# A change to a kernel

A Trainium2 kernel in Tile for eight cores. Each change is traced through the code before it is run; then its result is given, and at the end why.

## The inputs

From the reference program:

~~~python
D_MODEL = 1024
BATCH = 1
SEQ = 1024
DEPTH = 2
HEAD_DIM = 64
N_HEADS_GDN = D_MODEL // 2 // HEAD_DIM
N_HEADS_RWKV = D_MODEL // 2 // HEAD_DIM
W_GDN = N_HEADS_GDN * HEAD_DIM
W_RWKV = N_HEADS_RWKV * HEAD_DIM
CONV_WIDTH = 4
GDN_CHUNK = 64
RWKV_DECAY_LORA = 64
RWKV_ICLR_LORA = 64
RWKV_GATE_LORA = 128
RWKV_GN_EPS = 64e-5
RWKV_IN = 3 * W_RWKV + RWKV_DECAY_LORA + RWKV_ICLR_LORA + RWKV_GATE_LORA
AB_IN = 4 * W_GDN + 2 * N_HEADS_GDN + RWKV_IN
AB_SPLITS = [3 * W_GDN, 4 * W_GDN, 4 * W_GDN + N_HEADS_GDN, 4 * W_GDN + 2 * N_HEADS_GDN]
RWKV_SPLITS = [W_RWKV, 2 * W_RWKV, 3 * W_RWKV, 3 * W_RWKV + RWKV_DECAY_LORA,
               3 * W_RWKV + RWKV_DECAY_LORA + RWKV_ICLR_LORA]
N_HEADS_RET = 8
RET_KEY_DIM = D_MODEL // N_HEADS_RET
RET_VAL_DIM = 2 * RET_KEY_DIM
W_RET_V = N_HEADS_RET * RET_VAL_DIM
RET_IN = 2 * D_MODEL + 2 * W_RET_V
RET_SPLITS = [D_MODEL, 2 * D_MODEL, 2 * D_MODEL + W_RET_V]
RET_CHUNK = 128
RET_GN_EPS = 1e-6
D_FF = 4 * D_MODEL
~~~

The reference program's inputs, by name, type and shape, before any split over the cores:

~~~text
x: bfloat16 [1, 1024, 1024]
norm_mix_pre: bfloat16 [2, 1024]
norm_mix_post: bfloat16 [2, 1024]
norm_mlp_pre: bfloat16 [2, 1024]
norm_mlp_post: bfloat16 [2, 1024]
mlp_w_up: bfloat16 [2, 1024, 4096]
mlp_w_down: bfloat16 [2, 4096, 1024]
ab_w_in: bfloat16 [1, 1024, 3856]
gdn_conv_w: bfloat16 [1, 4, 1536]
gdn_a_log: bfloat16 [1, 8]
gdn_dt_bias: bfloat16 [1, 8]
gdn_norm_w: bfloat16 [1, 64]
rwkv_mu: bfloat16 [1, 1792]
rwkv_w0: bfloat16 [1, 512]
rwkv_w2: bfloat16 [1, 64, 512]
rwkv_a0: bfloat16 [1, 512]
rwkv_a2: bfloat16 [1, 64, 512]
rwkv_g2: bfloat16 [1, 128, 512]
rwkv_k_k: bfloat16 [1, 512]
rwkv_k_a: bfloat16 [1, 512]
rwkv_r_k: bfloat16 [1, 8, 64]
rwkv_ln_w: bfloat16 [1, 512]
rwkv_ln_b: bfloat16 [1, 512]
ab_w_out: bfloat16 [1, 1024, 1024]
ret_w_in: bfloat16 [1, 1024, 6144]
ret_gn_w: bfloat16 [1, 2048]
ret_w_out: bfloat16 [1, 2048, 1024]
~~~

## The kernel

This version passes the check below. Parts that the changes do not touch are left out, as marked.

~~~python
import numpy as np
import ml_dtypes
from concourse import mybir
import concourse.bass as bass
from concourse.kernels.custom_comms import mesh
from concourse.libnrt import PhysicalAddress, get_dma_mask_from_physical, logical_to_physical_core_id
F32 = mybir.dt.float32
BF = mybir.dt.bfloat16
A = mybir.AluOpType
AF = mybir.ActivationFunctionType
AX = mybir.AxisListType
GROUPS = [list(range(8))]
EM5 = float(np.exp(-0.5))
LVL = (1, 2, 4, 8, 16)
def input_shard_spec():
    c8 = ("core_a", "core_b", "hbm")
    return {
        "gdn_a_log": (None, c8),
        "gdn_dt_bias": (None, c8),
        "rwkv_k_k": (None, c8),
        "rwkv_k_a": (None, c8),
        "rwkv_r_k": (None, c8, None),
        "rwkv_ln_w": (None, c8),
        "rwkv_ln_b": (None, c8),
        "ret_gn_w": (None, c8),
    }
def _consts():
# ... lines 28 to 31 left out
    ident = np.eye(128)
# ... lines 33 to 40 left out
    for s in LVL:
        b = q // s
        m = (b[:, None] == b[None, :] + 1) & (b[:, None] % 2 == 1)
        bits["lv%d" % s] = np.tile(m.T, (4, 1))
    bits["blk"] = (i[:, None] // 32) == (i[None, :] // 32)
    bits["id32"] = np.tile(np.eye(32), (4, 1))
# ... lines 47 to 86 left out
def kernel(tc, ins, outs):
    nc = tc.nc
    V, S, G, PE = nc.vector, nc.scalar, nc.gpsimd, nc.tensor
# ... lines 90 to 94 left out
    TT, TS, STT, CP, MM = V.tensor_tensor, V.tensor_scalar, V.scalar_tensor_tensor, V.tensor_copy, PE.matmul
    GT = G.tensor_tensor
    DMA = nc.sync.dma_start
    def after(dma, inst):
        tc.add_manual_dep(dma.ins, inst.ins.name, mybir.DependencyInfo(mybir.DependencyClass.Sync, mybir.DependencyReason.DATA), reason="keep the queue free")
    NOSYNC = mybir.DependencyInfo(mybir.DependencyClass.NoSync, mybir.DependencyReason.DATA)
    def order(a, b):
        tc.add_manual_dep(a.ins, b.ins.name, NOSYNC, reason="issue order")
    tab_now, tab_users = [], []
    def ACT(out, in_, func, **kw):
        i = S.activation(out, in_, func, **kw)
        if func in (AF.Ln, AF.Exp, AF.Silu, AF.Tanh):
            if tab_now:
                tc.add_manual_dep(i.ins, tab_now[-1].ins.name, NOSYNC, reason="table set")
            tab_users.append(i)
        return i
    def table(name):
        p = S.preload_act_table_set(name)
        for u in tab_users:
            tc.add_manual_dep(p.ins, u.ins.name, NOSYNC, reason="table set")
        tab_users.clear()
        tab_now.append(p)
    LNEXP, SILU = "natural_log_exp_and_others", "silu_and_others"
    from contextlib import ExitStack
    with ExitStack() as es:
        CP_ = es.enter_context(tc.sbuf_pool(name="cst", bufs=1))
        RG = es.enter_context(tc.sbuf_pool(name="ring", bufs=6))
        psx = ExitStack()
        psp = [psx.enter_context(tc.psum_pool(name="ps0", bufs=2))]
        def ps32(tag="pa"):
            return psp[0].tile([128, 512], F32, tag=tag, name="L%d_" % __import__("sys")._getframe(1).f_lineno)
        def ps16(tag="pa"):
            return psp[0].tile([128, 1024], BF, tag=tag, name="L%d_" % __import__("sys")._getframe(1).f_lineno)
        cb = CP_.tile([128, cn["cb"].shape[1]], BF, name="cb")
        identt = CP_.tile([128, 128], BF, name="identt")
        ident = identt[:]
        def C(k):
            return cb[:, off[k][0]:off[k][1]]
        mh = CP_.tile([128, 16], F32, name="mh")
        G.memset(mh[:], -0.5)
        eps6 = CP_.tile([128, 1], F32, name="eps6")
        eps64 = CP_.tile([128, 1], F32, name="eps64")
# ... lines 137 to 139 left out
        xown = CP_.tile([128, 1024], BF, name="xown")
        wn = {}
        def bcrow(P, src, n, name, eng):
            t = P.tile([128, n], BF, name=name)
            eng.dma_start(out=t[:], in_=src.partition_broadcast(128))
            return t
        def ring(src, gate=None):
            t = RG.tile([128, 8, 1024], BF, tag="ring", name="rg")
            for h in range(2):
                d = DMA(out=t[:, h * 4:h * 4 + 4], in_=src[:, h * 4:h * 4 + 4, :])
                if gate is not None:
                    after(d, gate)
            return t
        def ring_up(layer, j, gate=None):
            return ring(ins["mlp_w_up"][layer].rearrange("(k p) f -> p k f", p=128)[:, :, j * 1024:(j + 1) * 1024], gate)
        def ring_down(layer, j, gate=None):
            return ring(ins["mlp_w_down"][layer, j * 1024:(j + 1) * 1024, :].rearrange("(i p) d -> p i d", p=128), gate)
        def rsq(P, ss, n, scale, eps):
            t = P.tile([128, n], F32, name="rsqa", bufs=2)
            TS(out=t[:], in0=ss, scalar1=scale, scalar2=eps, op0=A.mult, op1=A.add)
            r = P.tile([128, n], F32, name="rsqb", bufs=2)
            GT(out=r[:], in0=t[:], in1=mh[:, 0:n], op=A.pow)
            return r
        def rstd(P, ss, np_=128, n=1, scale=1.0 / 1024, eps=None, name="rst"):
            t = P.tile([128, n], F32, name=name + "a", bufs=2)
            ACT(t[0:np_], ss, AF.Ln, scale=scale, bias=(eps6 if eps is None else eps)[0:np_])
            o = P.tile([128, n], F32, name=name + "b", bufs=2)
            ACT(o[0:np_], t[0:np_], AF.Exp, scale=-0.5)
            return o
        def exchange(pairs, **kw):
            with tc.collective(replica_groups=GROUPS, shared_outs=[o for o, _ in pairs], sems=len(pairs)) as cc:
                incs = [cc.remote_dma_broadcast_einops(o, i, remote_sem=cc.sems[j], **kw) for j, (o, i) in enumerate(pairs)]
                for j, (o, _) in enumerate(pairs):
                    cc.wait_inc(cc.sems[j], incs[j], acquire=[o])
        def fl(t):
            return t.rearrange("p a b -> p (a b)")
        def warm(n, inst):
            p = ps32("pa")
            for i in range(n):
                order(PE.matmul(p[:], lhsT=ident, rhs=cb[:, 0:512], start=True, stop=True), inst)
        lastf = [None]
        def post(P, f, wpost, scl):
            ss = P.tile([128, 2], F32, name="jss")
            tmp = P.tile([128, 1024], F32, name="jtmp")
            for i in range(2):
                sq = P.tile([128, 512], BF, name="jsq", tag="jsc", bufs=2)
                ACT(sq[:], f[i][:], AF.Square, accum_out=ss[:, i:i + 1])
                if i == 0:
                    b2 = P.tile([128, 1], F32, name="jb2")
# ... lines 189 to 193 left out
            t = P.tile([128, 1], F32, name="jt")
            fac = P.tile([128, 1], F32, name="jfac")
# ... lines 196 to 201 left out
        def junction(P, f, wpost, hin, scl, wpre, fill=8):
# ... lines 203 to 205 left out
            h16 = P.tile([128, 1024], BF, name="h16")
            uo = P.tile([128, 8, 128], BF, name="juo")
# ... lines 208 to 210 left out
            for i in range(2):
                p = ps16("pa")
                for k in range(4):
                    lastf[0] = PE.transpose(p[:, k * 128:(k + 1) * 128], h16[:, (i * 4 + k) * 128:(i * 4 + k + 1) * 128], ident)
                if wpre is None:
                    (CP if i == 0 else S.copy)(fl(uo[:, i * 4:i * 4 + 4]), p[:, 0:512])
                else:
                    TT(out=uo[:, i * 4:i * 4 + 4], in0=p[:, 0:512].rearrange("p (a b) -> p a b", b=128),
                       in1=wpre[:, i * 4:i * 4 + 4].unsqueeze(2).to_broadcast([128, 4, 128]), op=A.mult)
# ... lines 220 to 222 left out
            sq = P.tile([128, 1024], BF, name="jsq2")
            s2 = P.tile([128, 1], F32, name="js2")
            ACT(sq[:], hbuf[:], AF.Square, accum_out=s2[:])
            ms = P.tile([128, 1], F32, name="jms")
            TS(out=ms[:], in0=s2[:], scalar1=1.0 / 1024, scalar2=1e-6, op0=A.mult, op1=A.add)
            inv = P.tile([128, 1], F32, name="jinv")
            V.reciprocal(out=inv[:], in_=ms[:])
            return uo, ms, inv
        def mlp_scale(P, inv):
            s2n = P.tile([128, 1], F32, name="s2n")
            TT(out=s2n[:], in0=inv[:], in1=inv[:], op=A.mult)
            TS(out=s2n[:], in0=s2n[:], scalar1=1.0 / 1024, scalar2=None, op0=A.mult)
            lns = P.tile([128, 1], F32, name="lns")
            ACT(lns[:], inv[:], AF.Ln)
            return s2n, lns
        def mlp(P, uo, ups, downs):
            hT = P.tile([128, 32, 128], BF, name="hT")
            for b in range(8):
                w = ups[b // 2]
                p = ps32("pa")
                for i in range(4):
                    fo = (b % 2) * 512 + i * 128
                    for k in range(8):
                        MM(p[:, i * 128:(i + 1) * 128], lhsT=w[:, k, fo:fo + 128], rhs=uo[:, k, :], start=(k == 0), stop=(k == 7))
                rl = P.tile([128, 512], BF, name="rl", bufs=3)
# ... lines 248 to 250 left out
            for ft, i in [(ft, i) for ft in range(24) for i in range(2)] + [(ft, i) for i in range(2) for ft in range(24, 32)]:
                lastf[0] = MM(f[i][:], lhsT=hT[:, ft, :], rhs=downs[ft // 8][:, ft % 8, i * 512:(i + 1) * 512], start=(ft == 0), stop=(ft == 31))
            return f
        with tc.sbuf_pool(name="m0", bufs=1) as P:
            esG = ExitStack()
            PG = esG.enter_context(tc.sbuf_pool(name="m0g", bufs=1))
            PB = esG.enter_context(tc.sbuf_pool(name="m0b", bufs=1))
            esA = ExitStack()
            PA = esA.enter_context(tc.sbuf_pool(name="m0a", bufs=1))
            PEr = esA.enter_context(tc.sbuf_pool(name="m0e", bufs=1))
            rA = RG.tile([128, 2, 8, 4, 128], BF, tag="ring", name="rgA")
            rB = RG.tile([128, 8192], BF, tag="ring", name="rgB")
            rC = RG.tile([128, 8192], BF, tag="ring", name="rgC")
            uTh0 = [rA[:, i] for i in range(2)]
            cols = {}
            def carve(t, n):
                o = cols.get(id(t), 0)
                cols[id(t)] = o + n
                return t[:, o:o + n]
            MT_ = [128, 128, 128, 80]
            win = [carve(rB, 8 * m).rearrange("p (k m) -> p k m", m=m) for m in MT_]
            winl = carve(rB, 2048).rearrange("p (k m) -> p k m", m=256)
            ls = carve(rB, 2048).rearrange("p (k m) -> p k m", m=256)
            pc = [carve(rC, 1028) for _ in range(4)]
            w2p = carve(rC, 1024).rearrange("p (a b) -> p a b", b=512)
            wa0 = carve(rC, 1024).rearrange("p (a b) -> p a b", b=512)
            g2 = carve(rC, 512)
            wr = ins["ab_w_in"][0].rearrange("(k p) c -> p k c", p=128)
            xf = ins["x"][0]
            nc.scalar.dma_start(out=ident, in_=cd["id"][:, :])
            nrow = carve(rC, 128)[0:32]
            nc.scalar.dma_start(out=nrow[0:16], in_=ins["norm_mix_pre"].rearrange("l (k p) -> (l k) p", p=128))
            nc.scalar.dma_start(out=nrow[16:32], in_=ins["norm_mlp_pre"].rearrange("l (k p) -> (l k) p", p=128))
            mu = PA.tile([128, 4], BF, name="mu")
# ... lines 285 to 288 left out
            oh = PA.tile([8, 1], BF, name="oh")
            DMA(out=xown[:], in_=xf[bass.ds(pid * 128, 128), :])
            DMA(out=x8, in_=xf.rearrange("(n t) d -> n t d", t=128)[:, 127, :])
            with nc.allow_non_contiguous_dma("one column"):
                DMA(out=oh[:], in_=cd["prev"][bass.ds(pid, 1), :, :].rearrange("o a b -> (o a) b"))
            ones1 = PA.tile([1, 128], BF, name="ones1")
            G.memset(ones1[:], 1.0)
            cw = PA.tile([128, 2, 4], BF, name="cw")
            dg3 = PA.tile([128, 2, 66], BF, name="dg3")
            dgc = PA.tile([128, 2, 4, 128], BF, name="dgc")
            dg2 = PA.tile([128, 2, 128], BF, name="dg2")
            G.memset(cw[:], 0.0)
            G.memset(cw[64:128, 1, 3:4], 1.0)
            G.memset(dg3[:], 0.0)
            G.memset(w2p[64:128, 0, :], 0.0)
            G.memset(w2p[0:64, 1, :], 0.0)
            ab = P.tile([128, 2], BF, name="ab")
            rows = P.tile([128, 6, 64], BF, name="rows")
            colc = P.tile([128, 5], F32, name="colc")
            sel = P.tile([128, 8 * 128], BF, name="sel")
            G.memset(sel[:], 0.0)
            late_loads = []
            def wload(T, j, o):
                return DMA(out=win[T][:, :, j * 64:(j + 1) * 64], in_=wr[:, :, bass.ds(pid * 64 + o, 64)])
            DMA(out=winl, in_=wr[:, :, 3600:3856])
            DMA(out=w2p[0:64, 0, :], in_=ins["rwkv_w2"][0])
# ... lines 315 to 325 left out
            with nc.allow_non_contiguous_dma("small columns"):
                cwd = ins["gdn_conv_w"][0].rearrange("j c -> c j")
                DMA(out=cw[0:64, 0, :], in_=cwd[bass.ds(pid * 64 + 512, 64), :])
                DMA(out=cw[64:128, 0, :], in_=cwd[bass.ds(pid * 64 + 1024, 64), :])
                DMA(out=cw[0:64, 1, :], in_=cwd[bass.ds(pid * 64, 64), :])
            wload(2, 0, 2064)
            wload(2, 1, 2576)
            DMA(out=ab[:, 0:1], in_=ins["gdn_a_log"][0].partition_broadcast(128))
            DMA(out=ab[:, 1:2], in_=ins["gdn_dt_bias"][0].partition_broadcast(128))
            LL = late_loads.append
# ... lines 336 to 348 left out
            def rb(i, n=8):
                return rows[:, i, :].unsqueeze(1).to_broadcast([128, n, 64])
            def cb3(ap, n=8):
                return ap.unsqueeze(2).to_broadcast([128, n, 64])
            wcol = CP_.tile([128, 4, 8], BF, name="wcol")
            p = ps16("pb")
            PE.transpose(p[:, 0:32], nrow, ident[0:32, 0:32])
            CP(wcol[:].rearrange("p a b -> p (a b)"), p[:, 0:32])
            def norm_rows(x, np_, nm):
                sqd = PA.tile([128, 1024], BF, name="sqd")
                ss = PA.tile([128, 2], F32, name="xss", bufs=2)
                ACT(sqd[0:np_, 0:512], x[:, 0:512], AF.Square, accum_out=ss[0:np_, 0:1])
                STT(out=sqd[0:np_, 512:1024], in0=x[:, 512:1024], scalar=1.0, in1=x[:, 512:1024], op0=A.mult, op1=A.mult, accum_out=ss[0:np_, 1:2])
                s1 = PA.tile([128, 1], F32, name="xs1", bufs=2)
                TT(out=s1[0:np_], in0=ss[0:np_, 0:1], in1=ss[0:np_, 1:2], op=A.add)
                r = rstd(PA, s1[0:np_], np_)
                u = PA.tile([128, 1024], BF, name="xu", bufs=2)
                TS(out=u[0:np_], in0=x, scalar1=r[0:np_], scalar2=None, op0=A.mult)
                return u
            for T in range(4):
                G.memset(pc[T][:, 0:3], 0.0)
            def proj(T, h):
                p = ps32("pa")
                m = MT_[T]
                for k in range(8):
                    MM(p[0:m, :], lhsT=win[T][:, k, :], rhs=uTh0[k // 4][:, 4 * h:4 * h + 4, k % 4, :], start=(k == 0), stop=(k == 7))
                (CP if h == 0 else S.copy)(pc[T][0:m, 3 + 512 * h:515 + 512 * h], p[0:m, :])
            table(LNEXP)
            u = norm_rows(xown[:], 128, 0)
            uo = PA.tile([128, 8, 128], BF, name="uo")
            for i in range(2):
                p = ps16("pb")
                for k in range(4):
                    PE.transpose(p[:, k * 128:(k + 1) * 128], u[:, (i * 4 + k) * 128:(i * 4 + k + 1) * 128], ident)
                TT(out=uo[:, i * 4:i * 4 + 4], in0=p[:, 0:512].rearrange("p (a b) -> p a b", b=128),
                   in1=wcol[:, 0, i * 4:i * 4 + 4].unsqueeze(2).to_broadcast([128, 4, 128]), op=A.mult)
# ... lines 385 to 387 left out
            uown = PA.tile([128, 8, 129], BF, name="uown", tag="xu", bufs=2)
# ... lines 389 to 399 left out
            rp = PA.tile([128, 2, 129], F32, name="rp", tag="xu", bufs=2)
            CP(rp[:], p[:].rearrange("p (a b) -> p a b", b=256)[:, :, 0:129])
            xs = PA.tile([128, 2, 128], F32, name="xs", tag="xu", bufs=2)
# ... lines 403 to 405 left out
            lin = PA.tile([128, 128], BF, name="lin")
            gin = PA.tile([128, 128], BF, name="gin")
# ... lines 408 to 411 left out
            thf = PA.tile([128, 8, 64], F32, name="thf", tag="sqd")
# ... lines 413 to 423 left out
            lr = P.tile([128, 8, 256], BF, name="lr")
# ... lines 425 to 428 left out
            cf = PG.tile([128, 448], F32, name="cf")
            G.tensor_copy(cf[:, 0:320], cb[:, 0:320])
            G.tensor_copy(cf[:, 320:448], ident)
            Xr = PB.tile([128, 8, 128], BF, name="Xr", tag="Xr")
            G.memset(Xr[:], 0.0)
            gmA = PB.tile([128, 8, 2, 128], BF, name="gmA")
            gmB = PB.tile([128, 8, 128], BF, name="gmB")
            G.memset(gmA[:], 0.0)
            G.memset(gmB[:], 0.0)
            kv = P.tile([128, 8, 128], BF, name="kv")
            qz = P.tile([128, 8, 128], BF, name="qz")
            rkr = P.tile([128, 8, 128], BF, name="rkr")
            vr = P.tile([128, 8, 64], BF, name="vr")
            ba = P.tile([128, 8, 2], F32, name="ba")
            def conv(T, dst, b):
                p = ps32("pa")
                for i in range(4):
                    n = b * 4 + i
                    for j in range(4):
                        MM(p[:, i * 128:(i + 1) * 128], lhsT=pc[T][:, n * 128 + j:n * 128 + j + 128], rhs=dgc[:, T, j, :], start=(j == 0), stop=(j == 3))
                ACT(fl(dst[:, b * 4:b * 4 + 4]), p[:], AF.Silu)
# ... lines 450 to 460 left out
            vsum = PG.tile([128, 8], F32, name="vsum")
            V.tensor_reduce(out=vsum[:], in_=vr[:], axis=AX.X, op=A.add)
            vrc = P.tile([128, 8, 64], BF, name="vrc")
            STT(out=vrc[:], in0=cb3(vsum[:]), scalar=-1.0 / 64, in1=vr[:], op0=A.mult, op1=A.add)
            beta = PG.tile([128, 8], F32, name="beta")
# ... lines 466 to 478 left out
            an = PEr.tile([128, 8, 64], BF, name="an")
            gate_inst = TS(out=an[:], in0=ta, scalar1=-0.5, scalar2=-0.5, op0=A.mult, op1=A.add)
            am = PEr.tile([128, 8, 64], BF, name="am")
# ... lines 482 to 490 left out
            e_in = PEr.tile([128, 8, 64], BF, name="e_in")
            e_ex = PEr.tile([128, 8, 64], BF, name="e_ex")
            e_mi = PEr.tile([128, 8, 64], BF, name="e_mi")
            e_ha = PEr.tile([128, 8, 64], BF, name="e_ha")
# ... lines 495 to 498 left out
            kkr = PEr.tile([128, 8, 64], BF, name="kkr")
            TT(out=kkr[:], in0=kr, in1=rb(0), op=A.mult)
            sq = PEr.tile([128, 8, 64], BF, name="sqr")
            TT(out=sq[:], in0=kkr[:], in1=kkr[:], op=A.mult)
            ssr = PB.tile([128, 8], F32, name="ssr")
# ... lines 504 to 511 left out
            Dr = PB.tile([64, 8], F32, name="Dr")
            ACT(Dr[:], pd[0:64, 0:8], AF.Exp, scale=-0.5 * EM5, bias=colc[0:64, 4:5])
            TS(out=beta[:], in0=beta[:], scalar1=0.5, scalar2=0.5, op0=A.mult, op1=A.add)
            nbeta = PG.tile([128, 8], F32, name="nbeta")
            TS(out=nbeta[:], in0=beta[:], scalar1=-1.0, scalar2=None, op0=A.mult)
            xa_ = PG.tile([128, 8], F32, name="xa_")
            TT(out=xa_[:], in0=ba[:, :, 1], in1=ab[:, 1:2].to_broadcast([128, 8]), op=A.add)
            nab = PG.tile([128, 8], F32, name="nab")
            STT(out=nab[:], in0=xa_[:], scalar=-1.0, in1=xa_[:], op0=A.mult, op1=A.min)
            ea = PG.tile([128, 1], F32, name="ea")
            ACT(ea[:], ab[:, 0:1], AF.Exp)
            sp = PG.tile([128, 8], F32, name="sp")
            ACT(sp[:], nab[:], AF.Exp)
            ACT(sp[:], sp[:], AF.Ln, bias=1.0)
            gg = PG.tile([128, 8], F32, name="gg")
            STT(out=gg[:], in0=xa_[:], scalar=0.0, in1=sp[:], op0=A.max, op1=A.add)
            TS(out=gg[:], in0=gg[:], scalar1=ea[:], scalar2=-1.0, op0=A.mult, op1=A.mult)
            kk = PEr.tile([128, 8, 64], BF, name="kk")
            bn = an
            Rr = PB.tile([128, 8, 128], BF, name="Rr")
            rt = PB.tile([128, 8, 64], BF, name="rt")
            kt = PEr.tile([128, 8, 64], BF, name="kt", tag="kkr")
            bt = PEr.tile([128, 8, 64], BF, name="bt", tag="sqr")
            kh = PB.tile([128, 8, 64], BF, name="kh")
            bh = PB.tile([128, 8, 64], BF, name="bh")
            rcm = PEr.tile([64, 8, 4, 128], BF, name="rcm")
# ... lines 538 to 541 left out
            def to_cm(j, src, cp):
                p = ps16("pb")
                for n in range(8):
                    PE.transpose(p[0:64, n * 128:(n + 1) * 128], src[:, n, 0:64], ident)
                cp(rcm[:, :, j, :], p[0:64, :].rearrange("p (a b) -> p a b", b=128))
# ... lines 547 to 558 left out
            def pull(fill, n, inst):
                for _ in range(n):
                    m = next(fill, None)
                    if m is not None:
                        order(m, inst)
            def diag(PI, nm, Xall):
                Xd = PI.tile([128, 8, 128], BF, name="Xd", tag="Xd" + nm)
                for b in range(2):
                    TT(out=Xd[:, b * 4:b * 4 + 4], in0=Xall(b), in1=C("blk").unsqueeze(1).to_broadcast([128, 4, 128]), op=A.mult)
                return Xd
            def inverse(nm, PI, X, Xd, tag, fill=None):
                def filler(n, inst):
                    if fill:
                        pull(fill, n, inst)
                cur = None
                for s in LVL:
                    p = ps32(tag)
                    for n in range(8):
                        m = MM(p[:, n * 32:n * 32 + 32], lhsT=Xd[:, n, :], rhs=id32 if cur is None else cur[:, n, :], start=True, stop=True)
                    filler(1, m)
                    Z = PI.tile([128, 8, 32], BF, name="Z", tag="Zi" + nm, bufs=2)
                    TT(out=Z[:], in0=p[:, 0:256].rearrange("p (a b) -> p a b", b=32), in1=C("lv%d" % s).unsqueeze(1).to_broadcast([128, 8, 32]), op=A.mult)
                    new = PI.tile([128, 8, 32], BF, name="Ui", tag="Ui" + nm, bufs=2)
                    if cur is None:
                        TT(out=new[:], in0=Z[:], in1=id32.unsqueeze(1).to_broadcast([128, 8, 32]), op=A.add)
                    else:
                        p = ps32(tag)
                        MM(p[:, 0:256], lhsT=ident, rhs=fl(cur[:]), start=True, stop=False, skip_group_check=True)
                        for n in range(8):
                            for j in range(4):
                                r = slice(32 * j, 32 * j + 32)
                                m = MM(p[r, n * 32:n * 32 + 32], lhsT=T[r, n, :], rhs=Z[r, n, :], start=False, stop=True, tile_position=(32 * j, 32 * j), skip_group_check=True)
                        filler(2, m)
                        S.copy(fl(new[:]), p[:, 0:256])
                    cur = new
                    T = PI.tile([128, 8, 32], BF, name="Ti", tag="Ti" + nm, bufs=2)
                    V.transpose(out=fl(T[:]), in_=fl(cur[:]))
                T64 = PI.tile([64, 8, 64], BF, name="T64", tag="T64" + nm)
                G.memset(T64[0:32, :, 32:64], 0.0)
# ... lines 598 to 604 left out
                V1 = PI.tile([128, 8, 32], BF, name="V1", tag="Zi" + nm, bufs=2)
                for r1, cp in ((64, CP), (0, S.copy)):
                    cp(fl(V1[r1:r1 + 32]), p[r1:r1 + 32, 0:256])
                U = PI.tile([128, 8, 128], BF, name="U", tag="U" + nm)
                for b in range(2):
# ... lines 610 to 612 left out
                for n in range(8):
# ... lines 614 to 616 left out
                    MM(p[32:64, 256 + n * 32:256 + n * 32 + 32], lhsT=V1[0:32, n, :], rhs=T[0:32, n, :], start=True, stop=True, tile_position=(0, 32))
                for r1, cp in ((64, CP), (0, S.copy)):
                    cp(U[r1:r1 + 32, :, r1 + 32:r1 + 64], p[r1:r1 + 32, 0:256].rearrange("p (a b) -> p a b", b=32))
                CP(T64[32:64, :, 0:32], p[32:64, 256:512].rearrange("p (a b) -> p a b", b=32))
                V2 = PI.tile([64, 8, 64], BF, name="V2", tag="Xd" + nm)
                p = ps32(tag)
                for n in range(8):
                    MM(p[0:64, n * 64:n * 64 + 64], lhsT=X(n)[64:128, 0:64], rhs=U[64:128, n, 64:128], start=True, stop=True)
                for b, cp in ((0, CP), (1, S.copy)):
                    cp(fl(V2[:, b * 4:b * 4 + 4]), p[0:64, b * 256:b * 256 + 256])
                p = ps32(tag)
                for n in range(8):
                    o = slice(n * 64, n * 64 + 64)
                    MM(p[0:64, o], lhsT=T64[:, n, :], rhs=V2[:, n, :], start=True, stop=True)
                for b, cp in ((0, CP), (1, S.copy)):
                    cp(U[0:64, b * 4:b * 4 + 4, 64:128], p[0:64, b * 256:b * 256 + 256].rearrange("p (a b) -> p a b", b=64))
                return U
            Xdr = diag(PB, "r", lambda b: Xr[:, b * 4:b * 4 + 4])
            for T in range(2):
                TT(out=dgc[:, T], in0=ident.unsqueeze(1).to_broadcast([128, 4, 128]), in1=cw[:, T, :].unsqueeze(2).to_broadcast([128, 4, 128]), op=A.mult)
            table(SILU)
            for h in range(2):
                proj(0, h)
            for b in range(2):
                conv(0, kv, b)
            table(LNEXP)
            pg = ps32("pa")
            MM(pg[:, 0:8], lhsT=cf[:, 0:128], rhs=gg[:], start=True, stop=True)
            MM(pg[:, 8:16], lhsT=cf[:, 128:256], rhs=gg[:], start=True, stop=True)
            MM(pg[0:64, 16:24], lhsT=cf[:, 256:320], rhs=gg[:], start=True, stop=True)
            gcs = PG.tile([128, 16], F32, name="gcs")
            CP(gcs[:], pg[:, 0:16])
            bd = PG.tile([64, 8], F32, name="bd")
            ACT(bd[:], pg[0:64, 16:24], AF.Exp)
            gcm = PG.tile([64, 2, 8, 128], BF, name="gcm")
            ssg = PG.tile([128, 16], F32, name="ssg")
            lnr = PG.tile([128, 16], F32, name="lnr")
            rAB = PG.tile([128, 16], F32, name="rAB")
            es_ = PG.tile([128, 24], F32, name="es_")
            sx = PG.tile([128, 16], F32, name="sx")
            def key_norm(j, src):
                o = slice(8 * j, 8 * j + 8)
                sq = PG.tile([128, 8, 64], BF, name="sqg", tag="sqq")
                TT(out=sq[:], in0=src[:, :, 0:64], in1=src[:, :, 0:64], op=A.mult)
                V.tensor_reduce(out=ssg[:, o], in_=sq[:], axis=AX.X, op=A.add)
                ACT(lnr[:, o], ssg[:, o], AF.Ln, bias=eps6[:])
                p = ps16("pa")
                for n in range(8):
                    m = PE.transpose(p[0:64, n * 128:(n + 1) * 128], src[:, n, 0:64], ident)
                (CP if j == 0 else S.copy)(fl(gcm[:, j]), p[0:64, :])
                return m
            def decay_rows(j):
                o = slice(8 * j, 8 * j + 8)
                pgt = ps32("pa")
                PE.transpose(pgt[0:8, 0:128], rAB[:, o], cf[:, 320:448])
                MM(pgt[32:40, 0:128], lhsT=rAB[:, o], rhs=cf[:, 320:448], start=True, stop=True, tile_position=(0, 32))
                ghl = PG.tile([40, 128], BF, name="ghl", bufs=2)
                G.memset(ghl[:], 0.0)
                CP(ghl[0:8, :], pgt[0:8, 0:128])
                TT(out=ghl[32:40, :], in0=pgt[32:40, 0:128], in1=ghl[0:8, :], op=A.subtract)
                return ghl
            def decay(nm, dst, ghl, scale, bias):
                for b in range(2):
                    p = ps32("pa")
                    MM(p[:], lhsT=ident, rhs=C(nm).unsqueeze(1).to_broadcast([128, 4, 128]), start=True, stop=False, skip_group_check=True)
                    for i in range(4):
                        so_ = (b * 4 + i) * 128
                        MM(p[:, i * 128:(i + 1) * 128], lhsT=sel[0:40, so_:so_ + 128], rhs=ghl[:], start=False, stop=True, skip_group_check=True)
                    for i in range(4):
                        n = b * 4 + i
                        ACT(dst[:, n, :], p[:, i * 128:(i + 1) * 128], AF.Exp, scale=scale, bias=bias[:, n:n + 1])
            def proj_fill():
                for h in range(2):
                    p = ps32("pa")
                    for k in range(8):
                        m = MM(p[:], lhsT=win[1][:, k, :], rhs=uTh0[k // 4][:, 4 * h:4 * h + 4, k % 4, :], start=(k == 0), stop=(k == 7))
                        if k == 7:
                            (CP if h == 0 else S.copy)(pc[1][:, 3 + 512 * h:515 + 512 * h], p[:])
                        yield m
            fill = proj_fill()
            pull(fill, 3, key_norm(0, kv))
# ... lines 698 to 700 left out
            El = PG.tile([128, 8, 128], BF, name="El", tag="Zg")
            Eu = PG.tile([128, 8, 128], BF, name="Eu", tag="Tg")
            Xg = PG.tile([128, 8, 128], BF, name="Xg")
            atT = PG.tile([128, 8, 128], BF, name="atT")
            decay("negl", El, decay_rows(0), -1.0, sx)
            for b in range(2):
                p = ps32("pa")
                for i in range(4):
                    n = b * 4 + i
                    MM(p[:, i * 128:(i + 1) * 128], lhsT=gcm[:, 0, n, :], rhs=gcm[:, 0, n, :], start=True, stop=True)
                for i in range(4):
                    n = b * 4 + i
                    STT(out=Xg[:, n, :], in0=p[:, i * 128:(i + 1) * 128], scalar=nbeta[:, n:n + 1], in1=El[:, n, :], op0=A.mult, op1=A.mult)
            nrA = PG.tile([128, 8], F32, name="nrA")
            TS(out=nrA[:], in0=rAB[:, 0:8], scalar1=-1.0, scalar2=None, op0=A.mult)
            ACT(es_[:, 0:16], sx[:], AF.Exp)
            Xdg = diag(PG, "g", lambda b: Xg[:, b * 4:b * 4 + 4])
            Ug = inverse("g", PG, lambda n: Xg[:, n, :], Xdg, "pi")
            Ur = inverse("r", PB, lambda n: Xr[:, n, :], Xdr, "pj", fill)
            for _ in fill:
                pass
            table(SILU)
            for b in range(2):
                conv(1, qz, b)
            table(LNEXP)
            kp = am
            STT(out=kp[:], in0=am[:], scalar=1.0, in1=kr, op0=A.add, op1=A.mult)
            TT(out=kt[:], in0=kp[:], in1=e_mi[:], op=A.mult)
            TT(out=rt[:], in0=r_, in1=e_in[:], op=A.mult)
            to_cm(2, kt, CP)
            to_cm(1, rt, S.copy)
            for b in range(4):
                p = ps32("pb")
                for i in range(2):
                    n = b * 2 + i
                    MM(p[:, i * 256:(i + 1) * 256], lhsT=rcm[:, n, 2, :], rhs=fl(rcm[:, n, 0:2, :]), start=True, stop=True)
                V.copy_predicated(out=gmA[:, b * 2:b * 2 + 2].rearrange("p a b c -> p a (b c)"), mask=C("mrw").bitcast(u16)[:, 0:256].unsqueeze(1).to_broadcast([128, 2, 256]),
                                  data=p[:].rearrange("p (a b) -> p a b", b=256))
            p = ps32("pb")
            for n in range(8):
                MM(p[:, n * 64:(n + 1) * 64], lhsT=gmA[:, n, 0, :], rhs=vrc[:, n, :], start=True, stop=True)
            S.copy(Rr[:, :, 64:128], p[:].rearrange("p (a b) -> p a b", b=64))
            for b in range(2):
                p = ps32("pb")
# ... lines 745 to 747 left out
                V.copy_predicated(out=gmB[:, b * 4:b * 4 + 4], mask=C("mrw").bitcast(u16)[:, 256:384].unsqueeze(1).to_broadcast([128, 4, 128]),
                                  data=p[:].rearrange("p (a b) -> p a b", b=128))
            GT(out=kh[:], in0=kp[:], in1=e_ha[:], op=A.mult)
            GT(out=bh[:], in0=bn[:], in1=e_ha[:], op=A.mult)
            dgr = PB.tile([64, 8, 64], F32, name="dgr")
            GT(out=dgr[:], in0=identf.unsqueeze(1).to_broadcast([64, 8, 64]), in1=Dr[:].unsqueeze(2).to_broadcast([64, 8, 64]), op=A.mult)
            Rg = PB.tile([128, 8, 128], BF, name="Rg")
            qe = PB.tile([128, 8, 64], BF, name="qe")
            kd = PB.tile([128, 8, 64], BF, name="kd")
            gl = PB.tile([128, 8, 128], BF, name="gl")
            gz, lwg = gl[:, :, 0:64], gl[:, :, 64:128]
            sb8 = PB.tile([128, 8], F32, name="sb8")
            TT(out=sb8[:], in0=es_[:, 0:8], in1=nbeta[:], op=A.mult)
            GT(out=Rg[:, :, 0:64], in0=kv[:, :, 0:64], in1=cb3(sb8[:]), op=A.mult)
            GT(out=Rg[:, :, 64:128], in0=kv[:, :, 64:128], in1=cb3(beta[:]), op=A.mult)
            GT(out=kd[:], in0=kv[:, :, 0:64], in1=cb3(es_[:, 8:16]), op=A.mult)
            dgg = PB.tile([64, 8, 64], F32, name="dgg")
            GT(out=dgg[:], in0=identf.unsqueeze(1).to_broadcast([64, 8, 64]), in1=bd[:].unsqueeze(2).to_broadcast([64, 8, 64]), op=A.mult)
            key_norm(1, qz)
            TS(out=lnr[:, 8:16], in0=lnr[:, 8:16], scalar1=-0.5, scalar2=-float(np.log(8.0)), op0=A.mult, op1=A.add)
            TT(out=rAB[:, 8:16], in0=gcs[:, 0:8], in1=lnr[:, 8:16], op=A.add)
            ACT(es_[:, 16:24], rAB[:, 8:16], AF.Exp)
            decay("negu", Eu, decay_rows(1), 1.0, nrA)
            for b in range(2):
                p = ps32("pa")
                for i in range(4):
                    n = b * 4 + i
                    MM(p[:, i * 128:(i + 1) * 128], lhsT=gcm[:, 0, n, :], rhs=gcm[:, 1, n, :], start=True, stop=True)
                TT(out=fl(atT[:, b * 4:b * 4 + 4]), in0=p[:], in1=fl(Eu[:, b * 4:b * 4 + 4]), op=A.mult)
            GT(out=qe[:], in0=qz[:, :, 0:64], in1=cb3(es_[:, 16:24]), op=A.mult)
            GT(out=gz, in0=qz[:, :, 64:128], in1=rb(4), op=A.mult)
            rk1 = PEr.tile([128, 8, 64], BF, name="rk1", tag="sqr")
            GT(out=rk1[:], in0=r_, in1=kp[:], op=A.mult)
            GT(out=rk1[:], in0=rk1[:], in1=rb(5), op=A.mult)
            bon = PB.tile([128, 8], F32, name="bon")
            V.tensor_reduce(out=bon[:], in_=rk1[:], axis=AX.X, op=A.add)
            tg = PB.tile([128, 8, 64], BF, name="tg")
            GT(out=lwg, in0=gate, in1=rb(2), op=A.mult)
            GT(out=tg[:], in0=vr[:], in1=cb3(bon[:]), op=A.mult)
            GT(out=tg[:], in0=tg[:], in1=rb(3), op=A.add)
            GT(out=tg[:], in0=tg[:], in1=gate, op=A.mult)
            wout = RG.tile([128, 8, 1024], BF, tag="ring", name="rg")
            wod = ins["ab_w_out"][0]
# ... lines 791 to 798 left out
            def solve(nm, U, R, lh, dg, tag, k2=None, v2=None):
                WU = (P2 if nm == "g" else PB).tile([128, 8, 128], BF, name="WU", tag="WUg" if nm == "g" else "Xdr")
                for b in range(2):
                    p = ps32(tag)
                    for i in range(4):
                        n = b * 4 + i
                        MM(p[:, i * 128:(i + 1) * 128], lhsT=U[:, n, :], rhs=R[:, n, :], start=True, stop=True)
                    (CP if b == 0 else S.copy)(fl(WU[:, b * 4:b * 4 + 4]), p[:])
                AT = dg
                NN = P2.tile([64, 8, 64], F32, name="NN", tag="NN" + nm)
                QT = (PG if nm == "g" else PB).tile([64, 8, 128], BF, name="QT", tag="Zg" if nm == "g" else "Xr")
                p = ps32(tag)
                for n in range(8):
                    MM(p[0:64, n * 64:(n + 1) * 64], lhsT=WU[:, n, 0:64], rhs=lh[:, n, :], start=True, stop=True)
                TT(out=fl(AT[:]), in0=p[0:64, :], in1=fl(dg[:]), op=A.add)
                p = ps32(tag)
                for n in range(8):
                    o = slice(n * 64, (n + 1) * 64)
                    if v2 is not None:
                        MM(p[0:64, o], lhsT=k2[:, n, :], rhs=v2[:, n, :], start=True, stop=False)
                    MM(p[0:64, o], lhsT=lh[:, n, :], rhs=WU[:, n, 64:128], start=(v2 is None), stop=True)
                S.copy(fl(NN[:]), p[0:64, :])
                return WU, AT, NN, QT
            def queries(nm, arT, lq):
                WU, _, _, QT = sol[nm]
                for b in range(2):
                    p = ps32("pa")
                    for i in range(4):
                        n = b * 4 + i
                        o = slice(i * 128, i * 128 + 128)
                        m = MM(p[:, o], lhsT=WU[:, n, :], rhs=arT(n), start=True, stop=False, skip_group_check=True)
                        order(MM(p[0:64, o], lhsT=lq[:, n, :], rhs=ident, start=False, stop=True, skip_group_check=True), m)
                        yield m
                    S.copy(fl(QT[:, b * 4:b * 4 + 4]), p[0:64, :])
            sol = {}
            sol["g"] = solve("g", Ug, Rg, kd, dgg, "pi")
            sol["r"] = solve("r", Ur, Rr, bh, dgr, "pj", k2=kh, v2=vrc)
            stt, sb = {}, {}
            ob = P2.tile([128, 8, 128], BF, name="ob")
            ocm = P2.tile([128, 8, 128], BF, name="ocm")
            def chain(nm, tag, fill, nf):
                _, AT, NN, _ = sol[nm]
                st = P2.tile([64, 8, 64], F32, name="st", tag="st" + nm)
                G.memset(st[:, 0, :], 0.0)
                G.tensor_copy(st[:, 1, :], NN[:, 0, :])
                t = P2.tile([64, 8, 64], BF, name="sb", tag="sb" + nm)
# ... lines 845 to 852 left out
            eps8 = P2.tile([128, 4, 2], F32, name="eps8")
# ... lines 854 to 856 left out
            def out_local():
                for h in range(2):
                    y = ps32("pb")
                    ys.append(y)
                    for i in range(4):
                        n = h * 4 + i
                        o = slice(i * 128 + 64, i * 128 + 128)
                        m = MM(y[:, o], lhsT=gmA[:, n, 1, :], rhs=vrc[:, n, :], start=(i == 0), stop=False, skip_group_check=True)
                        if i == 0:
                            m0 = m
                        else:
                            order(m, m0)
                        m = MM(y[:, o], lhsT=gmB[:, n, :], rhs=sol["r"][0][:, n, 64:128], start=False, stop=False, skip_group_check=True)
                        order(m, m0)
                        yield m
                        o = slice(i * 128, i * 128 + 64)
                        m = MM(y[:, o], lhsT=atT[:, n, :], rhs=sol["g"][0][:, n, 64:128], start=False, stop=False, skip_group_check=True)
                        order(m, m0)
                        yield m
            def out(h):
                sl = slice(h * 4, h * 4 + 4)
                y = ys[h]
                for i in range(4):
                    n = h * 4 + i
                    for nm, o in (("r", i * 128 + 64), ("g", i * 128)):
                        MM(y[:, o:o + 64], lhsT=sol[nm][3][:, n, :], rhs=sb[nm][:, n, :], start=False, stop=True, skip_group_check=True)
                sqf = P2.tile([128, 8, 64], BF, name="sqf", bufs=2)
                ACT(fl(sqf[:]), y[:], AF.Square)
                so = P2.tile([128, 8], F32, name="so", bufs=2)
                V.tensor_reduce(out=so[:], in_=sqf[:], axis=AX.X, op=A.add)
                STT(out=so[:], in0=so[:], scalar=1.0 / 64, in1=eps8[:].rearrange("p a b -> p (a b)"), op0=A.mult, op1=A.add)
                ro = P2.tile([128, 8], F32, name="ro", bufs=2)
                ACT(so[:], so[:], AF.Ln)
                ACT(ro[:], so[:], AF.Exp, scale=-0.5)
                t1 = P2.tile([128, 8, 64], BF, name="t1", bufs=2)
                TT(out=fl(t1[:]), in0=y[:], in1=fl(gl[:, sl]), op=A.mult)
                TT(out=ob[:, sl].rearrange("p a (c b) -> p (a c) b", b=64), in0=t1[:], in1=cb3(ro[:]), op=A.mult)
                TT(out=ob[:, sl, 64:128], in0=ob[:, sl, 64:128], in1=tg[:, sl], op=A.add)
            def out_cm(h):
                sl = slice(h * 4, h * 4 + 4)
                p = ps16("pj")
                for i in range(4):
                    t = PE.transpose(p[:, i * 128:(i + 1) * 128], ob[:, h * 4 + i, :], ident)
                warm(3 if h == 0 else 5, t)
                CP(fl(ocm[:, sl]), p[:, 0:512])
            from itertools import chain as join
            fg = join(queries("g", lambda n: atT[:, n, :], qe), out_local())
# ... lines 904 to 911 left out
            oall = P2.tile([128, 8, 128], BF, name="oall")
# ... lines 913 to 921 left out
        with tc.sbuf_pool(name="m1", bufs=1, reuse_waits="tile") as P:
            hb["h"] = P.tile([128, 1024], F32, name="hbuf")
            uTh = [P.tile([128, 8, 2, 128], BF, name="uTh%d" % i) for i in range(4)]
            wri = P.tile([128, 8, 768], BF, name="wri")
# ... lines 926 to 930 left out
            rope = P.tile([128, 2, 1024], BF, name="rope")
            DMA(out=rope[:].rearrange("p a b -> p (a b)"), in_=rope_d[:, :])
            gam = P.tile([128, 2, 1024], BF, name="gam")
            DMA(out=gam[:].rearrange("p a b -> p (a b)"), in_=gam_d[bass.ds(pid, 1), :].rearrange("o f -> (o f)").partition_broadcast(128))
            gnw = P.tile([128, 256], BF, name="gnw")
# ... lines 936 to 940 left out
            tab = P.tile([128, 2, 2, 1024], BF, name="tab")
# ... lines 942 to 946 left out
            def rwo_load(j, gate=None):
                return ring(ins["ret_w_out"][0, j * 1024:(j + 1) * 1024, :].rearrange("(i p) d -> p i d", p=128), gate)
# ... lines 949 to 951 left out
            rr = P.tile([128, 3], F32, name="rr")
            CP(rr[:, 1:2], inv[:])
            TS(out=rr[:, 2:3], in0=ms[:], scalar1=1e-6, scalar2=None, op0=A.mult)
            lms = P.tile([128, 1], F32, name="lms")
            ACT(lms[:], ms[:], AF.Ln)
            ACT(rr[:, 0:1], lms[:], AF.Exp, scale=-0.5)
            rra = P.tile([128, 8, 3], F32, name="rra")
# ... lines 959 to 961 left out
            qk = P.tile([128, 2, 1024], BF, name="qk")
# ... lines 963 to 971 left out
            for a in (1, 0):
                for h in range(2):
                    sl = slice(h * 512, h * 512 + 512)
                    raw = P.tile([128, 512], BF, name="raw", bufs=2)
                    S.copy(raw[:], pq[a][h][:])
                    t0 = P.tile([128, 512], BF, name="rt0", bufs=2)
                    t1 = P.tile([128, 512], BF, name="rt1", bufs=2)
# ... lines 979 to 986 left out
            ktm = P.tile([128, 8, 128], BF, name="ktm")
            ocm = P.tile([128, 8, 2, 128], BF, name="ocm1", tag="gam")
            sc8 = P.tile([128, 8, 128], BF, name="sc8")
            vv, gw, Sp, yn = [], [], [None], {}
            caus = C("caus").unsqueeze(1).to_broadcast([128, 4, 128])
            def vg(n):
                p = ps32("pa")
                for k in range(8):
                    MM(p[:], lhsT=uTh[k // 2][:, n, k % 2, :], rhs=wri[:, k, 256:768], start=(k == 0), stop=(k == 7))
                v_ = P.tile([128, 256], BF, name="vv", bufs=4)
                g_ = P.tile([128, 256], BF, name="gw", bufs=4)
                ACT(v_[:], p[:, 0:256], AF.Copy, scale=rra[:, n, 1:2])
                ACT(g_[:], p[:, 256:512], AF.Silu, scale=rra[:, n, 0:1])
                GT(out=g_[:], in0=g_[:], in1=gnw[:], op=A.mult)
                vv.append(v_)
                gw.append(g_)
            def kt_sc(b):
                p = ps16("pb")
                for i in range(4):
                    n = b * 4 + i
                    PE.transpose(p[:, i * 128:(i + 1) * 128], qk[:, 1, n * 128:(n + 1) * 128], ident)
                S.copy(fl(ktm[:, b * 4:b * 4 + 4]), p[:, 0:512])
                p = ps32("pb")
                for i in range(4):
                    ts_ = slice((b * 4 + i) * 128, (b * 4 + i + 1) * 128)
                    MM(p[:, i * 128:(i + 1) * 128], lhsT=qk[:, 1, ts_], rhs=qk[:, 0, ts_], start=True, stop=True)
                TT(out=sc8[:, b * 4:b * 4 + 4], in0=p[:].rearrange("p (a b) -> p a b", b=128), in1=caus, op=A.mult)
            def attend(n):
# ... lines 1015 to 1019 left out
                if n < 7:
                    MM(pst[:, 0:256], lhsT=ktm[:, n, :], rhs=vv[n][:], start=(n == 0), stop=True, skip_group_check=True)
                    t = P.tile([128, 256], BF, name="Sp", bufs=2)
                    S.copy(t[:], pst[:, 0:256])
                    Sp.append(t)
                bs = P.tile([128, 6], F32, name="bs", bufs=3)
                V.bn_stats(out=bs[:], in_=py[:, 0:256])
                mv = P.tile([128, 2], F32, name="mv", bufs=3)
                V.bn_aggr(out=mv[:], in_=bs[:])
                ve = P.tile([128, 1], F32, name="ve", bufs=3)
                TT(out=ve[:], in0=mv[:, 1:2], in1=rra[:, n, 2:3], op=A.add)
                rs = P.tile([128, 1], F32, name="rs", bufs=3)
                GT(out=rs[:], in0=ve[:], in1=mh[:, 0:1], op=A.pow)
                y = P.tile([128, 256], BF, name="yn", bufs=3)
# ... lines 1034 to 1036 left out
            def flip(n):
                pt = ps16("pb")
                for j in range(2):
                    lastf[0] = PE.transpose(pt[:, j * 128:(j + 1) * 128], yn[n][:, j * 128:(j + 1) * 128], ident)
                CP(fl(ocm[:, n]), pt[:, 0:256])
# ... lines 1042 to 1055 left out
            oall = P.tile([128, 8, 2, 128], BF, name="oall1", tag="rope")
# ... lines 1057 to 1069 left out
            fin = RG.tile([128, 7, 1024], BF, tag="ring", name="fin")
# ... lines 1071 to 1073 left out
            for i in range(2):
                o = P.tile([128, 512], BF, name="jo%d" % i)
# ... lines 1076 to 1096 left out
~~~

## The check

Each version is built for the chip and then run in the instruction-level simulator with its race detector on. The run must end, and the outputs must be finite and agree with the reference within bounds. A version can fail by a data race, a semaphore race, a deadlock, NaN or inf, wrong values, a read of memory that it has not written, or a refusal by the build. The simulator fills memory that was never written with NaN and refuses most reads of bytes that still belong to an earlier tile. Tile gives a tile its slot at its first write; tiles of one tag take their slots in the order in which the code first writes them, while other ready work may be reordered; a deadlock over slots is found when the kernel is built. The race detector takes semaphore waits and drains, with what follows from them, as order. Queue order serves between TensorE's matmuls and transposes, except in the row-tile case below; on another engine it does not order a compute instruction's write after an earlier compute instruction's read, whatever the distance. It also counts as data races, when nothing orders them, two engines on one PSUM bank and 32-partition quadrant, reads included; two matmuls from different row tiles of one tiling mode into one bank and quadrant; and two Pool instructions in which different Q7 cores both read or both write the same 16 partitions, the cores being counted from each operand's start partition. A wait on an engine's compute instruction covers its earlier compute instructions. Most reads of SBUF or PSUM bytes last written under another tensor's name are refused, padding included.

## Change 1, to the kernel above

~~~diff
--- before.py
+++ after.py
@@ -295,7 +295,7 @@
             G.memset(ones1[:], 1.0)
             cw = PA.tile([128, 2, 4], BF, name="cw")
             dg3 = PA.tile([128, 2, 66], BF, name="dg3")
-            dgc = PA.tile([128, 2, 4, 128], BF, name="dgc")
+            dgc = PA.tile([128, 1, 4, 128], BF, name="dgc")
             dg2 = PA.tile([128, 2, 128], BF, name="dg2")
             G.memset(cw[:], 0.0)
             G.memset(cw[64:128, 1, 3:4], 1.0)
@@ -632,7 +632,7 @@
                     cp(U[0:64, b * 4:b * 4 + 4, 64:128], p[0:64, b * 256:b * 256 + 256].rearrange("p (a b) -> p a b", b=64))
                 return U
             Xdr = diag(PB, "r", lambda b: Xr[:, b * 4:b * 4 + 4])
-            for T in range(2):
+            for T in range(1):
                 TT(out=dgc[:, T], in0=ident.unsqueeze(1).to_broadcast([128, 4, 128]), in1=cw[:, T, :].unsqueeze(2).to_broadcast([128, 4, 128]), op=A.mult)
             table(SILU)
             for h in range(2):
@@ -648,7 +648,10 @@
             CP(gcs[:], pg[:, 0:16])
             bd = PG.tile([64, 8], F32, name="bd")
             ACT(bd[:], pg[0:64, 16:24], AF.Exp)
-            gcm = PG.tile([64, 2, 8, 128], BF, name="gcm")
+            gcm = PG.tile([64, 8, 128], BF, name="gcm")
+            qcm = PG.tile([128, 8, 128], BF, name="qcm")
+            cwf = PG.tile([128, 4], F32, name="cwf")
+            CP(cwf[:], cw[:, 1, :])
             ssg = PG.tile([128, 16], F32, name="ssg")
             lnr = PG.tile([128, 16], F32, name="lnr")
             rAB = PG.tile([128, 16], F32, name="rAB")
@@ -660,10 +663,12 @@
                 TT(out=sq[:], in0=src[:, :, 0:64], in1=src[:, :, 0:64], op=A.mult)
                 V.tensor_reduce(out=ssg[:, o], in_=sq[:], axis=AX.X, op=A.add)
                 ACT(lnr[:, o], ssg[:, o], AF.Ln, bias=eps6[:])
+                if j == 1:
+                    return
                 p = ps16("pa")
                 for n in range(8):
                     m = PE.transpose(p[0:64, n * 128:(n + 1) * 128], src[:, n, 0:64], ident)
-                (CP if j == 0 else S.copy)(fl(gcm[:, j]), p[0:64, :])
+                CP(fl(gcm[:]), p[0:64, :])
                 return m
             def decay_rows(j):
                 o = slice(8 * j, 8 * j + 8)
@@ -707,7 +712,7 @@
                 p = ps32("pa")
                 for i in range(4):
                     n = b * 4 + i
-                    MM(p[:, i * 128:(i + 1) * 128], lhsT=gcm[:, 0, n, :], rhs=gcm[:, 0, n, :], start=True, stop=True)
+                    MM(p[:, i * 128:(i + 1) * 128], lhsT=gcm[:, n, :], rhs=gcm[:, n, :], start=True, stop=True)
                 for i in range(4):
                     n = b * 4 + i
                     STT(out=Xg[:, n, :], in0=p[:, i * 128:(i + 1) * 128], scalar=nbeta[:, n:n + 1], in1=El[:, n, :], op0=A.mult, op1=A.mult)
@@ -721,7 +726,16 @@
                 pass
             table(SILU)
             for b in range(2):
-                conv(1, qz, b)
+                acc = PG.tile([128, 512], F32, name="acc", tag="Tg")
+                o = b * 512
+                G.tensor_scalar(out=acc[:], in0=pc[1][:, o:o + 512], scalar1=cwf[:, 0:1], scalar2=None, op0=A.mult)
+                for j in range(1, 4):
+                    G.scalar_tensor_tensor(out=acc[:], in0=pc[1][:, o + j:o + j + 512], scalar=cwf[:, j:j + 1], in1=acc[:], op0=A.mult, op1=A.add)
+                ACT(fl(qcm[:, b * 4:b * 4 + 4]), acc[:], AF.Silu)
+                p = ps16("pa")
+                for i in range(4):
+                    PE.transpose(p[:, i * 128:(i + 1) * 128], qcm[:, b * 4 + i, :], ident)
+                S.copy(fl(qz[:, b * 4:b * 4 + 4]), p[:, 0:512])
             table(LNEXP)
             kp = am
             STT(out=kp[:], in0=am[:], scalar=1.0, in1=kr, op0=A.add, op1=A.mult)
@@ -772,7 +786,7 @@
                 p = ps32("pa")
                 for i in range(4):
                     n = b * 4 + i
-                    MM(p[:, i * 128:(i + 1) * 128], lhsT=gcm[:, 0, n, :], rhs=gcm[:, 1, n, :], start=True, stop=True)
+                    MM(p[:, i * 128:(i + 1) * 128], lhsT=gcm[:, n, :], rhs=qcm[0:64, n, :], start=True, stop=True)
                 TT(out=fl(atT[:, b * 4:b * 4 + 4]), in0=p[:], in1=fl(Eu[:, b * 4:b * 4 + 4]), op=A.mult)
             GT(out=qe[:], in0=qz[:, :, 0:64], in1=cb3(es_[:, 16:24]), op=A.mult)
             GT(out=gz, in0=qz[:, :, 64:128], in1=rb(4), op=A.mult)
~~~

### Trace

1. The hunks in order.
- `dgc` goes from [128, 2, 4, 128] to [128, 1, 4, 128] BF in pool PA, 1024 B per partition less.
- The build loop for `dgc` becomes `range(1)`.
- `gcm` goes from [64, 2, 8, 128] to [64, 8, 128]. New in PG are `qcm` [128, 8, 128] BF and `cwf` [128, 4] F32, the latter copied from `cw[:, 1, :]`.
- `key_norm` returns early for j = 1. Its j = 0 copy now targets all of `gcm`, on VectorE.
- The key Gram matmul reads `gcm[:, n, :]`.
- `conv(1, qz, b)` becomes four Pool instructions on `acc` (PG, tag "Tg"), a Silu into `qcm`, four PE transposes into a "pa" bank, and a ScalarE copy to `qz`.
- The attention matmul takes `rhs=qcm[0:64, n, :]`.

2. `dgc`. The only printed reader is `conv`, through `rhs=dgc[:, T, j, :]`. Printed calls left are `conv(0, kv, b)`, so index 0 alone is read, and `range(1)` writes it. Is index 1 read anywhere else? The printed lines show no such read. Lines 450 to 460 are left out, but they stand before the loop that fills `dgc`.

3. `cwf`. Its source rows are `cw[0:64, 1, :]`, loaded from `cwd` at `pid * 64`, and `cw[64:128, 1, :]`, which holds 0, 0, 0 from the memset and 1.0 in column 3. All four columns on 128 partitions are written before `CP(cwf[:], cw[:, 1, :])`. `cw` lives in PA, which is still in use at that point: the old `dgc` build read the same rows a few lines earlier. The cast from BF to F32 is exact.

4. The convolution arithmetic. The old form gives p[t, c] = sum over j of pc[c, n*128 + j + t] * cw[c, j].
- New, b = 0: o = 0. `tensor_scalar` reads columns 0 to 511 with `cwf[:, 0:1]`, then j = 1, 2, 3 read 1 to 512, 2 to 513 and 3 to 514.
- b = 1: o = 512. The last read, j = 3, is columns 515 to 1026.

The carve is 1028 wide. Columns 0 to 2 come from `G.memset(pc[T][:, 0:3], 0.0)` and columns 3 to 1026 from the two halves of `proj_fill`, at 3 + 512h to 515 + 512h. So column 1027, never written, stays unread. `for _ in fill: pass` stands before the new block, so both halves have been emitted. The sum is fp32 over BF weights as before; z channels take pc[c, t + 3], the unshifted value.

5. Is each Pool operand legal? `acc`, `pc[1]` and `cwf` are in SBUF, so the ban on Pool touching PSUM is not met. Start columns o + 1 and o + 3 are odd BF elements; the Trainium skill (SBUF) asks only for element alignment, here 2 bytes. Mixed BF and F32 inputs already occur in `GT(out=qe[:], in0=qz..., in1=cb3(es_...))`. The printed baseline has no `G.tensor_scalar` or `G.scalar_tensor_tensor`, and the Trainium skill does not say whether Pool carries the second one. This remains a question about the builder, not a finding.

6. Order among the Pool instructions. `tensor_scalar` writes `acc`; j = 1 reads and rewrites it in place, each element at its own position; j = 2 and j = 3 repeat. Every operand starts at partition 0 and spans 128, so core k has partitions 16k to 16k + 15 each time, and no two cores share a block. Each step depends on the previous write of `acc`, so Tile's tracked dependency puts a wait there, and that wait also covers the earlier read. `cwf` (VectorE) and `pc[1]` (VectorE for h = 0, ScalarE for h = 1) reach Pool by tracked dependencies as well.

7. Tag "Tg", one slot. `acc` is 512 * 4 = 2048 B and `Eu` is 8 * 128 * 2 = 2048 B. `Eu = PG.tile(...)` is called earlier, but its first write is in `decay("negu", Eu, ...)`, after the new block. Does the early call take the slot? No: slots go at first write, giving acc(0), acc(1), Eu. acc(0) is released by its Silu, acc(1) by the second Silu, then `Eu` follows. Silu 0 needs only Pool's four operations and the table load. Nothing it waits on needs acc(1) or `Eu`, so there is no cycle. Each tile overwrites its 2048 B fully before being read, so no foreign or padding bytes are exposed. `Tig`, the inverse's tag, is a different string.

8. `qcm` and `qz`. `fl(qcm[:, b * 4:b * 4 + 4])` is 512 contiguous elements per partition: flat column i*128 + t is token b*512 + i*128 + t, the same block numbering n = b*4 + i. The transpose of `qcm[:, n, :]` is token by channel, 128 by 128, BF to BF through a 2 KiB `ps16` bank. The copy takes columns 0 to 511, exactly the four transposes' output. Thus `qz[:, n, 0:64]` is q and 64:128 is z, the old layout. Values match: Silu rounds to BF once in both versions, and transposition of BF is a move.

9. `gcm` and the attention matmul. `fl(gcm[:])` is [64, 1024], as is `p[0:64, :]`. The old second half was the transpose of `qz[:, n, 0:64]`, that is channel by token, which equals `qcm[0:64, n, :]`. Both matmul operands start at partition 0 with 64 rows. The early return in `key_norm(1, qz)` comes after `lnr` is written, and that call's result is discarded; `pull(fill, 3, key_norm(0, kv))` still receives `m`. Lines 698 to 700 are left out; no printed reader of `gcm` keeps the old indexing.

10. Waits that leave with the removed code. The j = 1 transposes and their copy disappear with their destination. `pc[1]` sits in ring tile rC, whose last readers may now include Pool rather than TensorE. A later ring load over that slot waits on the tile's tracked accessors, so Pool's reads are included. The "pa" banks pass between TensorE and ScalarE by tracked dependencies.

11. Activation tables. The new Silu goes through `ACT`, so it is held behind `table(SILU)` and the following `table(LNEXP)` waits for it. The `S.copy` to `qz` may run under either set; the Trainium skill (ScalarE) lists copy among the functions in every set.

12. Space. `gcm` gives up 2048 B, `qcm` takes 2048 B, `cwf` adds 16 B before padding, and `dgc` returns 1024 B in PA. Growth is negligible, though the total cannot be formed.

13. Weighing. Indices, layout, slots and order close on printed lines. The riskiest new access is the Pool chain over `acc` in the slot shared with `Eu`. It is closed by equal sizes, full writes, and `Eu`'s first write standing later in `decay("negu", ...)`. The remaining doubt is acceptance of `G.scalar_tensor_tensor` on Pool by the build, for which no printed line gives evidence either way. The forecast is a pass, with a build refusal as the main alternative.

Verdict before the run: it passes the check (chance of passing: 70 in 100).

### Result

The version was refused by the build.

~~~text
ValueError: I-1279: Engine Pool is invalid for TensorScalarPtr instruction. Must be DVE. A scalar_tensor_tensor runs only on the Vector engine (DVE), and the compiler refuses the program. Use nc.vector.scalar_tensor_tensor
~~~

## Trying a fix

The message refuses a TensorScalarPtr instruction on engine Pool and names scalar_tensor_tensor, which must run on DVE. The only such call on Pool is the line that the change adds, `G.scalar_tensor_tensor(out=acc[:], ...)`, issued for j = 1, 2, 3 in each of the two blocks: six instructions. Step 5 left this open and step 13 named it as the main doubt, but neither settled it. The other printed calls of this operation go through `STT`, which is `V.scalar_tensor_tensor`. The repair has to supply the multiply and add on an engine that has them. `STT` does so with the same operands and needs no new tile; splitting each step into two Pool instructions would need a product tile. The message does not name `G.tensor_scalar`, so that line stays on Pool.

~~~diff
--- before.py
+++ after.py
@@ -731,5 +731,5 @@
                 G.tensor_scalar(out=acc[:], in0=pc[1][:, o:o + 512], scalar1=cwf[:, 0:1], scalar2=None, op0=A.mult)
                 for j in range(1, 4):
-                    G.scalar_tensor_tensor(out=acc[:], in0=pc[1][:, o + j:o + j + 512], scalar=cwf[:, j:j + 1], in1=acc[:], op0=A.mult, op1=A.add)
+                    STT(out=acc[:], in0=pc[1][:, o + j:o + j + 512], scalar=cwf[:, j:j + 1], in1=acc[:], op0=A.mult, op1=A.add)
                 ACT(fl(qcm[:, b * 4:b * 4 + 4]), acc[:], AF.Silu)
                 p = ps16("pa")
~~~

The refused instruction kind no longer reaches Pool; the `Xg` line already uses `STT` with an F32 column as its scalar. The sum and the space are unchanged. New is the Pool to VectorE handover of `acc`, a tracked dependency, and each later step waits for the previous write. All operands start at partition 0. What remains is that `G.tensor_scalar` is refused too, or a fault of space or slots that the early stop hid. Chance of passing: 78 in 100.

The patched version passed the check.

The run confirms that the build takes `acc` steps on `STT`, and takes the remaining `G.tensor_scalar` on Pool, the risk that the forecast kept open; the patched version was not run on a chip. The patch cures the fault for the check. It gives up a part of the change: taps 1 to 3 of each half move from Pool to VectorE. The printed code shows no other place to mend.

## Why change 1 failed

The deciding rule comes from the message: a `scalar_tensor_tensor` has one engine, VectorE, and the build refuses it elsewhere. `G` is `nc.gpsimd`, so the engine alone decides, whatever the shapes, dtypes and waits. Before the change the convolution of q and z was `conv(1, qz, b)`, matmuls against `dgc` on TensorE, and the printed fused steps went through `STT`; that kept these lines clear of the rule.

On a chip. The build refuses this version, so no program exists and nothing reaches a chip.

The trace in hindsight. Step 5 reached the right line and left it open as "a question about the builder, not a finding". Step 13 then forecast a pass with a build refusal as the main alternative. The assumption was that an instruction method reached through `nc.gpsimd` may be emitted there.

The printed code before the change pointed the other way. Every printed `scalar_tensor_tensor` there goes to VectorE through the alias `STT`. Pool's printed compute is `GT`, `G.memset` and `G.tensor_copy`, even where Pool takes an elementwise chain such as the three `GT` calls that write `tg`. None of this states the rule, which the message does, and absence alone is weak evidence: `G.tensor_scalar` was just as new on Pool, and the patched version passed with it there. The absence still made the refusal weightier than 70 for a pass allowed, and step 13 overstated when it said that no printed line gives evidence either way.

Steps 4 and 7, on the taps and on the slot of tag "Tg", hold on the printed lines.

To carry over. When a change moves arithmetic to Pool, check each new instruction kind by itself against what the kernel already issues on that engine; a `scalar_tensor_tensor` there is refused by the build, whatever its operands.
